# A change to a kernel

A Trainium2 kernel in raw Bass for eight cores. Each change is traced through the code before it is run; then its result is given, and at the end why.

## The inputs

From the reference program:

~~~python
D_MODEL = 1024
BATCH = 4
SEQ = 8192
DEPTH = 2
A_WIDTH = D_MODEL // 2
CONV_WIDTH = 3
B_WIDTH = D_MODEL // 2
POOL_WINDOWS = (2, 4, 8, 16)
B_GROUPS = len(POOL_WINDOWS)
B_GROUP_DIM = B_WIDTH // B_GROUPS
EVEN_IN = 4 * A_WIDTH + 2 * B_WIDTH
EVEN_MIX = A_WIDTH + B_WIDTH
C_WIDTH = D_MODEL
C_HEADS = 8
C_HEAD_DIM = C_WIDTH // C_HEADS
CHUNK = 128
ODD_IN = 3 * C_WIDTH
N_EVEN = (DEPTH + 1) // 2
N_ODD = DEPTH // 2
EPS = 1e-6
def setup_inputs(seed: int = 0) -> dict:
    key = jax.random.key(seed)
    ks = jax.random.split(key, 16)
    f32 = jnp.float32
    nrm = lambda k, shape, s: jax.random.normal(k, shape, f32) * s
    return {
        "x": nrm(ks[0], (BATCH, SEQ, D_MODEL), 1.0),
        "pre_norm": 1.0 + nrm(ks[1], (DEPTH, D_MODEL), 0.05),
        "post_norm": 1.0 + nrm(ks[2], (DEPTH, D_MODEL), 0.05),
        "even_w_in": nrm(ks[3], (N_EVEN, D_MODEL, EVEN_IN), D_MODEL ** -0.5),
        "even_conv_w": nrm(ks[4], (N_EVEN, CONV_WIDTH, A_WIDTH), CONV_WIDTH ** -0.5),
        "even_pool_w": nrm(ks[5], (N_EVEN, B_GROUPS, B_GROUP_DIM, B_GROUP_DIM), B_GROUP_DIM ** -0.5),
        "even_pool_scale": 1.0 + nrm(ks[6], (N_EVEN, B_WIDTH), 0.1),
        "even_w_out": nrm(ks[7], (N_EVEN, EVEN_MIX, D_MODEL), EVEN_MIX ** -0.5),
        "odd_w_in": nrm(ks[8], (N_ODD, D_MODEL, ODD_IN), D_MODEL ** -0.5),
        "odd_ln_g": 1.0 + nrm(ks[9], (N_ODD, C_WIDTH), 0.05),
        "odd_ln_b": nrm(ks[10], (N_ODD, C_WIDTH), 0.02),
        "odd_w_s": nrm(ks[11], (N_ODD, C_HEADS, CHUNK, CHUNK), CHUNK ** -0.5),
        "odd_b_s": 1.0 + nrm(ks[12], (N_ODD, C_HEADS, CHUNK), 0.1),
        "odd_w_out": nrm(ks[13], (N_ODD, C_WIDTH, D_MODEL), C_WIDTH ** -0.5),
    }
~~~

## The kernel

This version passes the check below. Parts that the changes do not touch are left out, as marked.

~~~python
import numpy as np
import concourse.bass as bass
import concourse.mybir as mybir
from concourse.bass_utils import run_bass_kernel_spmd
from contextlib import ExitStack
F32 = mybir.dt.float32
BF16 = mybir.dt.bfloat16
AF = mybir.ActivationFunctionType
ALU = mybir.AluOpType
NCORES = 8
D = 1024
T = 512
NT = 8
NB = 2 * NT
HAL = 16
EPS = 1e-6
RD = 1.0 / 32
NA = 112
NA2 = 384
RING = 6
NPE = 2
def layer_of(k):
    return 0 if k < NT else 1
def _order():
    st = [("ldp", 0, 0), ("ldp", 0, 1), ("ldp", 0, 2), ("ldp", 0, 3), ("ldp", -1, 0),
          ("sq", 0, 0), ("var", 0, 0), ("w0", 0, 0), ("sq", 0, 1), ("var", 0, 1), ("pre", 0, 0), ("sq", 0, 2), ("var", 0, 2),
          ("pre", 0, 1), ("tr", 0, 0), ("w0", 0, 1), ("sq", 0, 3), ("var", 0, 3), ("tr", 0, 1), ("pre", 0, 2),
          ("pre", 0, 3), ("tr", 0, 2), ("tr", 0, 3), ("wx", 0, 0), ("plw", 0, 0), ("w0", 0, 3),
          ("sq", -1, 0), ("var", -1, 0), ("pre", -1, 0), ("w0", 0, 4), ("w0", 0, 2), ("wx", 0, 1), ("w0", 0, 6), ("w0", 0, 7)]
    for k in range(NB):
        p, n = k - 1, k + 1
        last = n == NB
        def nxt(*kinds):
            return [] if last else [(kind, n, i) for kind, i in kinds]
        def prv(*kinds):
            return [] if p < 0 else [(kind, p, i) for kind, i in kinds]
        head = []
        if k >= 2:
            head += [("st", k - 2, 3)]
        head += nxt(("ldp", 2), ("ldp", 3))
        mid1 = prv(("st", 0), ("ldr", 2))
        mid2 = prv(("st", 1), ("ldr", 3))
        mid2 += [("ldr", k, 0), ("ldr", k, 1)]
        if k + 2 < NB:
            mid2 += [("ldp", k + 2, 0), ("ldp", k + 2, 1)]
        mid3 = prv(("st", 2))
        if k == 1:
            head = [("ldr", 0, 0), ("ldr", 0, 1), ("ldp", 2, 0), ("ldp", 2, 1), ("ldp", 2, 2), ("ldp", 2, 3)]
        def out(u):
            return prv(("out", u), ("pvar", u))
        if k == 0:
            st += [("A", 0, 0), ("tr", -1, 0), ("fold", 0, 0), ("ldp", 1, 0), ("ldp", 1, 1), ("w0", 0, 5), ("wx", 0, 2)]
            st += [("A", 0, 1), ("A", -1, 0), ("A", -1, 1), ("conv", 0, 0), ("conv", 0, 1), ("w0", 0, 9), ("w0", 0, 10)]
            st += [("B", -1, 0), ("B", 0, 0), ("ldp", 1, 2), ("ldp", 1, 3), ("fold", 0, 1)]
            st += [("sq", 1, 0), ("var", 1, 0), ("sq", 1, 1), ("var", 1, 1), ("w0", 0, 8), ("wx", 0, 3), ("w0", 0, 11)]
            st += [("A", 0, 2), ("A", -1, 2), ("pre", 1, 0), ("pre", 1, 1), ("conv", 0, 2), ("B", -1, 1), ("B", 0, 1)]
            st += [("fold", 0, 2), ("sq", 1, 2), ("var", 1, 2), ("sq", 1, 3), ("var", 1, 3), ("wout0", 0, 0)]
            st += [("A", 0, 3), ("A", -1, 3), ("pre", 1, 2), ("pre", 1, 3), ("tr", 1, 0), ("tr", 1, 1), ("B", -1, 2), ("fold", 0, 3)]
            st += [("tr", 1, 2), ("tr", 1, 3), ("conv", 0, 3)]
            st += [("B", 0, 2), ("B", -1, 3), ("B", 0, 3)]
        elif layer_of(k) == 0:
            st += head
            st += [("A", k, 0)] + nxt(("sq", 0), ("sq", 1))
            st += [("B", k, 0)] + prv(("out", 0)) + nxt(("ssum", 0), ("var", 0)) + prv(("pvar", 0)) + [("conv", k, 0)]
            st += prv(("pst", 0)) + mid1
            st += [("A", k, 1)] + nxt(("pre", 0), ("pre", 1)) + [("conv", k, 1)]
            st += prv(("out", 1), ("pvar", 1)) + nxt(("sq", 2)) + prv(("pst", 1)) + mid2
            if k == 2:
                st += [("mask", 2, 0)]
            if k == NT - 1:
                st += [("wuz", k, h) for h in range(3)]
            st += [("B", k, 1)] + nxt(("sq", 3), ("tr", 0))
            st += [("A", k, 2)] + nxt(("ssum", 1), ("var", 1), ("tr", 1))
            st += prv(("out", 2), ("pvar", 2)) + [("conv", k, 2)] + [("setup1", 2, 0), ("setup2", 2, 0)] * (k == 2)
            st += prv(("pst", 2)) + mid3 + nxt(("pre", 2), ("pre", 3)) + [("B", k, 2)]
            if k == NT - 1:
                st += [("wuz", k, h) for h in range(3, 6)]
            st += [("A", k, 3)] + nxt(("tr", 2), ("tr", 3), ("gm", 0))
            st += prv(("out", 3), ("pvar", 3)) + [("conv", k, 3)] + prv(("pst", 3)) + [("B", k, 3)]
            if k == 2:
                st += [("wv", 2, 0)]
# ... lines 82 to 120 left out
ORDER = _order()
def _numbered(kinds):
    return {s: n + 1 for n, s in enumerate(s for s in ORDER if s[0] in kinds)}
def build_nc():
    TOK = NT * T
# ... lines 126 to 130 left out
    cst2_d = dt("cst2", [128, NA2], F32, kind="ExternalInput").ap()
    gpo_d = dt("gpo", [128, 2 * D], F32, kind="ExternalInput").ap()
# ... lines 133 to 143 left out
    with es:
        def sb(name, shape, dtype):
            return es.enter_context(nc.sbuf_tensor(name, shape, dtype))
        def ps(name, shape, dtype):
            return es.enter_context(nc.psum_tensor(name, shape, dtype))
        def sem(name):
            return es.enter_context(nc.semaphore(name))
# ... lines 151 to 155 left out
        hT = [sb(f"hT{i}", [128, 8, T], BF16) for i in range(2)]
# ... lines 157 to 167 left out
        tmpv, tmph = tmpa, tmps
        edge = sb("edge", [128, 4 * HAL], F32)
        vbuf = sb("vbuf", [128, 4, D], BF16)
        tmpo = [sb(f"tmpo{i}", [128, D], F32) for i in range(2)]
        gpo = sb("gpo_sb", [128, 2, D], F32)
        cst = sb("cstA", [128, NA], F32)
        cst2 = sb("cst2_sb", [128, NA2], F32)
        onesf = sb("onesf", [128, 128], F32)
        cterm = sb("cterm", [128, 8, 128], F32)
        wsT = sb("wsT_bf", [128, 8, 128], BF16)
        plw = sb("plw_bf", [128, 4, 128], BF16)
        identb = sb("identb", [128, 128], BF16)
        small = sb("small", [128, 354], F32)
        psG = [ps(f"psG{i}", [128, 2 * 512], F32) for i in range(3)]
        psO = ps("psO", [128, D], F32)
        s_cst, s_id, s_wst, s_bsb, s_plw, s_gpo = [
            sem(n) for n in ("cst_in", "ident_in", "wst_in", "bsb_in", "plw_in", "gpo_in")]
        s_ld = [sem(f"ring_in{i}") for i in range(RING)]
        s_st = [sem(f"stored{i}") for i in range(RING)]
        s_w0 = [sem(f"w0_{i}_in") for i in range(12)]
        s_wo = [sem(f"wout{i}_in") for i in range(2)]
        s_wv = sem("wv_in")
        s_wxp = [sem(f"wxp{j}_in") for j in range(4)]
        s_wz = [sem(f"wz{h}_in") for h in range(8)]
        g_eps, s_half, s_warm, s_ones, s_zero, s_rcnt, s_ident, s_masked, s_rows, s_cterm = [
            sem(n) for n in ("pool_eps", "half_done", "warm_done", "ones_done", "zeroed", "rcnt_done", "ident_done", "masked", "rowsums", "cterm_done")]
        p_tr, p_ch, p_ss, p_fold, p_v, p_sv, p_out = [
            sem(n) for n in ("pe_tr", "pe_chunk", "pe_ss", "pe_fold", "pe_v", "pe_sv", "pe_out")]
        a_table, a_sq, a_xs, a_fold, a_xa, a_za, a_xp, a_zp, a_vn, a_zh, a_po = [
            sem(n) for n in ("act_table", "act_sq", "act_xs", "act_fold", "act_xa", "act_za", "act_xp", "act_zp", "act_vn", "act_zh", "act_po")]
        d_var, d_xs, d_hT, d_halo, d_h, d_g, d_c1, d_c2, d_xh, d_sum, d_pool, d_edge, d_yb, d_bn, d_agg, \
            d_lnv, d_nm, d_sv, d_uz, d_pv, d_to, d_pg, d_tr, d_gm = [
                sem(n) for n in ("dve_var", "dve_xs", "dve_hT", "dve_halo", "dve_h", "dve_g", "dve_c1", "dve_c2",
                                 "dve_xh", "dve_sum", "dve_pool", "dve_edge", "dve_yb", "dve_bn", "dve_agg",
                                 "dve_lnv", "dve_nm", "dve_sv", "dve_uz", "dve_pv", "dve_to", "dve_pg", "dve_tr", "dve_gm")]
        g_r, g_c0, g_ya, g_lr, g_yh, g_pr, g_add = [
            sem(n) for n in ("pool_r", "pool_c0", "pool_ya", "pool_lr", "pool_yh", "pool_pr", "pool_add")]
        block = es.enter_context(nc.Block())
        cwc = lambda j, i: cst[:, 16 + j * 3 + i:17 + j * 3 + i]
# ... lines 207 to 233 left out
        nHT = {s: n + (n >= nTr["tr", 0, 3]) for s, n in nTr.items()}
        parts = {"A": ("xa", "gc", "za", "gb"), "B": ("xp", "zp"), "fold": ("f0", "f1"), "V": ("v0", "v1"), "H": ("z", "u"),
                 "S": ("s",), "tr": ("t",), "ssum": ("q",), "setup1": ("r0", "r1")}
# ... lines 237 to 244 left out
        number = {q: n for n, q in enumerate(units)}
        def bank(s, part):
            n = number[s, part] % 6
            return psG[n // 2][:, (n % 2) * 512:(n % 2 + 1) * 512]
# ... lines 249 to 255 left out
        for s in ORDER:
            if s[0] == "st":
                r = use["ldr", s[1], s[2]] % RING
                out_of[r] += 2 if s == ("st", NB - 1, 3) else 1
                stored[s] = (s_st[r], 16 * out_of[r])
        def pso(k, u):
            return psO[:, :] if k < NB - 1 or u == 3 else psG[u][:, :]
        @block.sync
        def _(e):
            def ring_free(s):
                n = use[s] - RING
                if n < 0:
                    return
                kind, k, u = uses[n]
                if kind == "ldp":
                    e.wait_ge(a_xs, nPre["pre", k, u])
                    if k < 1:
                        e.wait_ge(d_xs, nPre["pre", k, u])
                else:
                    e.wait_ge(*stored["st", k, u])
            for s in ORDER:
                kind, k, u = s
                if kind in ("ldp", "ldr"):
                    ti = max(k, 0) % NT
                    rows = HAL if k < 0 else 128
                    src = xh_d if k < 0 else (x_d if layer_of(k) == 0 else x1_d)[ti * T + u * 128:ti * T + u * 128 + 128, :]
                    ring_free(s)
                    if layer_of(k) == 1:
                        e.wait_ge(*stored["st", k - NT, u])
                    if s == ("ldp", 1, 0):
                        e.wait_ge(s_w0[4], 16)
                    if s == ("ldp", 1, 2):
                        e.wait_ge(s_w0[7], 16)
                    if parts_of(s) == 1:
                        e.dma_start(out=row(kind, k, u)[0:rows, :], in_=src).then_inc(loaded(kind, k, u)[0], 16)
                    else:
                        for a in range(4):
                            e.dma_start(out=row(kind, k, u)[32 * a:32 * a + 32, :].rearrange("j (g e) -> j g e", g=4),
                                        in_=src[:, 256 * a:256 * a + 256].rearrange("(g j) e -> j g e", j=32)
                                        ).then_inc(loaded(kind, k, u)[0], 16)
                    if s == ("ldp", 0, 0):
                        e.dma_start(out=cst[:, :], in_=cst_d[:, :]).then_inc(s_cst, 16)
                    if s == ("ldp", 0, 1):
                        e.dma_start(out=cst2[:, :], in_=cst2_d[:, :]).then_inc(s_id, 16)
                    if s == ("ldp", 1, 3):
                        e.wait_ge(s_w0[11], 16)
                        e.dma_start(out=gpo[:, :, :], in_=gpo_d.rearrange("p (l d) -> p l d", l=2)).then_inc(s_gpo, 16)
                    if s == ("ldp", 2, 3):
                        e.dma_start(out=wm, in_=wst_d[:, :]).then_inc(s_wst, 16)
                        e.dma_start(out=cterm[:, :, :], in_=bsb_d.rearrange("p (h t) -> p h t", h=8)).then_inc(s_bsb, 16)
                elif kind == "st":
                    ti = k % NT
                    dst = (x1_d if layer_of(k) == 0 else out_d)[ti * T + u * 128:ti * T + u * 128 + 128, :]
                    if k < NB - 1:
                        e.wait_ge(g_add, nOut["out", k, u])
                    elif u == 3:
                        for eh in range(2):
                            e.wait_ge(d_to, nOut["out", k, u] + eh)
                            e.dma_start(out=dst[:, eh * 512:(eh + 1) * 512],
                                        in_=row("ldr", k, u)[:, eh * 512:(eh + 1) * 512]).then_inc(stored[s][0], 16)
                        continue
                    else:
                        e.wait_ge(d_to, nOut["out", k, u])
# ... lines 319 to 322 left out
        def _(e):
            def bank_free(s, part):
                n = number[s, part] - 6
                if n >= 0:
                    released(*units[n])
            def released(q, part):
                if part == "ha" or part == "gc":
                    e.wait_ge(d_h, nA[q])
# ... lines 331 to 353 left out
                    e.wait_ge(d_sv, nS[q])
                elif part == "t":
                    e.wait_ge(d_hT, nHT[q])
                elif part == "q":
                    e.wait_ge(d_var, nSum1["var", q[1], q[2]])
                elif part == "r0":
                    e.wait_ge(s_cterm, 4)
                elif part == "r1":
                    e.wait_ge(s_cterm, 8)
            def chunk(slot, dst, rhs, ready=None):
                for dk in range(8):
                    if ready is not None:
                        rows_ready(ready, dk)
                    i = e.matmul(out=dst, lhsT=Win[:, slot, dk, :], rhs=rhs[:, dk, :], start=(dk == 0), stop=(dk == 7))
                return i
            def rows_ready(k, dk):
                if k >= NPE:
                    e.wait_ge(d_gm, 8 * (k - NPE) + dk + 1)
                elif dk == 0:
                    e.wait_ge(d_hT, nHT["tr", k, 3] - (k == 0))
                elif dk == 4 and k == 0:
                    e.wait_ge(d_hT, nHT["tr", 0, 3])
            def warm(n):
                for _ in range(n):
                    e.matmul(out=psO[:, 0:512], lhsT=vbuf[:, 0, 0:128], rhs=vbuf[:, 0, 0:512], start=True, stop=True)
            e.wait_ge(s_warm, 1)
            for s in ORDER:
                kind, k, j = s
                if kind == "tr" and k < NPE:
                    if k == 0:
                        warm((14, 4, 4, 4)[j])
                    if k == 0 and j == 0:
                        e.wait_ge(s_ident, 1)
                    rows = HAL if k < 0 else 128
                    xi = xs[(nXs["sq", k, j] - 1) % 4]
                    dst = bank(s, "t").bitcast(BF16)
                    e.wait_ge(a_xs, nPre["pre", k, j])
                    if k < 1:
                        e.wait_ge(d_xs, nPre["pre", k, j])
                    bank_free(s, "t")
                    for dk in range(8):
                        i = e.transpose(out=dst[:, dk * 128:dk * 128 + rows], in_=xi[0:rows, dk * 128:(dk + 1) * 128],
                                        identity=identb[0:rows, 0:rows])
                    i.then_inc(p_tr, 1)
                elif kind in ("A", "B") and k < 0:
                    e.wait_ge(d_hT, nHT["tr", -1, 0])
                    if kind == "A":
                        bank_free(s, "ha")
                        e.wait_ge(s_w0[3 * j], 16)
                        chunk(6 * j, bank(s, "ha")[:, 0:HAL], hTh)
                        chunk(6 * j + 1, bank(s, "ha")[:, HAL:2 * HAL], hTh).then_inc(p_ch, 1)
                    else:
                        bank_free(s, "xp")
                        e.wait_ge(a_fold, 2 * j + 2)
                        chunk(6 * j + 4, bank(s, "xp")[:, 0:HAL], hTh).then_inc(p_ch, 1)
                elif kind in ("A", "B"):
                    if s == ("A", 0, 0):
                        warm(3)
                    for i, part in enumerate(parts[kind]):
                        if k == 0 and i % 2 == 0:
                            e.wait_ge(s_w0[3 * j + (2 if kind == "B" else i // 2)], 16)
                        bank_free(s, part)
                        chunk(6 * j + (4 if kind == "B" else 0) + i, bank(s, part), hT[par(k)],
                              k if s == ("A", k, 0) and i == 0 else None).then_inc(p_ch, 1)
                elif kind == "ssum":
                    e.wait_ge(a_sq, nSq["sq", k, 2 * j + 1])
                    bank_free(s, "q")
                    e.matmul(out=bank(s, "q")[:, 0:8], lhsT=blk, rhs=c_ss(k, 8 * j, 8 * j + 8), start=True,
                             stop=True).then_inc(p_ss, 1)
                elif kind == "fold":
                    e.wait_ge(s_plw, 16)
                    e.wait_ge(s_wxp[j], 16)
                    for dk in range(8):
                        part = f"f{dk // 4}"
                        if dk % 4 == 0:
                            bank_free(s, part)
                        i = e.matmul(out=bank(s, part)[:, dk % 4 * 128:dk % 4 * 128 + 128],
                                     lhsT=wxp[:, j, dk * 128:(dk + 1) * 128], rhs=plw[:, j, :], start=True, stop=True)
                        if dk % 4 == 3:
                            i.then_inc(p_fold, 1)
                elif kind == "V":
                    if nV[s] == 1:
                        e.wait_ge(s_wv, 64)
                    for eh in range(2):
                        part = f"v{eh}"
                        bank_free(s, part)
                        for dk in range(8):
                            if j == 0 and eh == 0:
# ... lines 442 to 445 left out
                elif kind == "H":
                    if k == NT:
                        e.wait_ge(s_wz[j], 16)
                    for i, part in enumerate(("z", "u")):
                        bank_free(s, part)
                        chunk(2 * j + i, bank(s, part), hT[par(k)]).then_inc(p_ch, 1)
                elif kind == "S":
                    bank_free(s, "s")
# ... lines 454 to 465 left out
                elif kind == "out":
# ... lines 467 to 477 left out
                    if k in (0, NT):
                        e.wait_ge(s_wo[l], 64)
                    for eh in range(2):
                        for ck in range(8):
# ... lines 482 to 486 left out
        @block.scalar
        def _(e):
            e.wait_ge(s_zero, 1)
            e.activation(out=small[:, 281:282], in_=small[:, 280:281], func=AF.Square).then_inc(a_table, 1)
            for s in ORDER:
                kind, k, j = s
                if kind == "sq":
                    rows = HAL if k < 0 else 128
                    e.wait_ge(*loaded("ldp", k, j))
                    q = next((q for q in nXs if nXs[q] == nXs[s] - 4), None)
                    if q is not None and q[1] < NPE:
                        e.wait_ge(p_tr, nTr["tr", q[1], q[2]])
                    elif q is not None:
                        e.wait_ge(d_tr, nTr["tr", q[1], q[2]] - 4 * NPE - 1)
                    if k >= NPE:
                        for g in range(4):
# ... lines 503 to 525 left out
                elif kind == "fold":
                    for half in range(2):
                        e.wait_ge(p_fold, 2 * j + 1 + half)
                        e.activation(out=Win[:, 6 * j + 4, 4 * half:4 * half + 4, :].rearrange("p k n -> p (k n)"),
                                     in_=bank(s, f"f{half}"), func=AF.Copy).then_inc(a_fold, 1)
                elif kind == "A" and k < 0:
                    e.wait_ge(p_ch, nCh[s, "ha"])
                    if nA[s] > 2:
                        e.wait_ge(d_h, nA[s] - 2)
                    e.activation(out=tmpa[nA[s] % 2][:, 0:2], in_=bank(s, "ha")[:, HAL - 2:HAL],
                                 func=AF.Copy).then_inc(a_xa, 1)
                elif kind == "A":
                    e.wait_ge(p_ch, nCh[s, "xa"])
                    if nA[s] > 2:
                        e.wait_ge(d_h, nA[s] - 2)
                    e.activation(out=tmpa[nA[s] % 2][:, :], in_=bank(s, "xa"), func=AF.Copy).then_inc(a_xa, 1)
                    e.wait_ge(p_ch, nCh[s, "za"])
                    if realA[s] > 2:
                        e.wait_ge(g_ya, realA[s] - 2)
                    e.activation(out=tmps[realA[s] % 2][:, :], in_=bank(s, "za"), func=AF.Silu).then_inc(a_za, 1)
                elif kind == "B" and k < 0:
                    e.wait_ge(p_ch, nCh[s, "xp"])
                    e.activation(out=xpbuf[j][:, 0:HAL], in_=bank(s, "xp")[:, 0:HAL], func=AF.Copy).then_inc(a_xp, 1)
                elif kind == "B":
                    e.wait_ge(p_ch, nCh[s, "xp"])
                    if k > 0:
                        e.wait_ge(d_xh, realB["B", k - 1, j])
                    e.activation(out=xpbuf[j][:, HAL:HAL + T], in_=bank(s, "xp"), func=AF.Copy).then_inc(a_xp, 1)
                    e.wait_ge(p_ch, nCh[s, "zp"])
                    if realB[s] > 2:
                        e.wait_ge(d_yb, realB[s] - 2)
                    e.activation(out=tmpz[realB[s] % 2][:, :], in_=bank(s, "zp"), func=AF.Silu).then_inc(a_zp, 1)
                elif kind == "vn":
                    e.wait_ge(d_nm, nV["V", k, j])
# ... lines 560 to 565 left out
                elif kind == "H":
                    e.wait_ge(p_ch, nCh[s, "z"])
                    if nH[s] > 2:
                        e.wait_ge(g_yh, nH[s] - 2)
                    else:
                        e.wait_ge(g_ya, len(realA))
                    e.activation(out=tmph[nH[s] % 2][:, :], in_=bank(s, "z"), func=AF.Silu).then_inc(a_zh, 1)
                elif kind == "out":
                    e.wait_ge(p_out, nOut[s])
# ... lines 575 to 590 left out
        def _(e):
            nSum = 0
            e.wait_ge(s_cst, 16)
            e.wait_ge(s_zero, 1)
            e.reciprocal(out=small[:, 282:346], in_=cst[:, 48:112]).then_inc(s_rcnt, 1)
            for s in ORDER:
                kind, k, j = s
                l = layer_of(k)
                if kind == "var" and k >= NPE:
                    lo, hi = vcols(k, j)
                    e.wait_ge(p_ss, 2 * (k - NPE) + j + 1)
                    e.tensor_scalar(out=c_var(k, lo, hi), in0=bank(("ssum", k, j), "q")[:, 0:8], scalar1=EPS,
                                    scalar2=None, op0=ALU.add).then_inc(d_var, 1)
                elif kind == "pre" and k < 1:
                    rows = HAL if k < 0 else 128
                    xi = xs[(nXs["sq", k, j] - 1) % 4]
                    e.wait_ge(g_r, nVar[var_of(k, j)])
                    e.tensor_scalar(out=xi.rearrange("p (c a i) -> p a c i", c=8, a=4)[0:rows, 2:4],
                                    in0=row("ldp", k, j).rearrange("p (a c i) -> p a c i", a=4, c=8)[0:rows, 2:4],
                                    scalar1=c_r(k, j, j + 1)[0:rows, :], scalar2=None, op0=ALU.mult).then_inc(d_xs, 1)
                    if s == ("pre", 0, 0):
                        e.wait_ge(s_id, 16)
                        e.tensor_copy(out=identb[:, :], in_=identf).then_inc(s_ident, 1)
                elif kind == "tr" and k >= NPE:
                    e.wait_ge(a_xs, nPre["pre", k, j])
                    if k >= 2 and j == 0:
                        e.wait_ge(p_ch, last_chunk[k - 2])
                    e.transpose(out=hT[par(k)][:, :, j * 128:(j + 1) * 128],
                                in_=xs[(nXs["sq", k, j] - 1) % 4].rearrange("p (c t) -> p c t", c=8)).then_inc(d_tr, 1)
                elif kind == "gm":
                    e.wait_ge(d_tr, 4 * (k - NPE + 1))
                    for c in range(8):
                        e.tensor_scalar(out=hT[par(k)][:, c, :], in0=hT[par(k)][:, c, :],
                                        scalar1=cst[:, l * 8 + c:l * 8 + c + 1], scalar2=None,
                                        op0=ALU.mult).then_inc(d_gm, 1)
                elif kind == "tr":
# ... lines 627 to 630 left out
                    if s == ("tr", 0, 3):
                        for c in (0, 4):
                            e.tensor_tensor(out=dst[:, c:c + 4, :],
                                            in0=src.rearrange("p (k t) -> p k t", k=8)[:, c:c + 4, 0:rows],
                                            in1=cst[:, l * 8 + c:l * 8 + c + 4].unsqueeze(2).to_broadcast([128, 4, rows]),
                                            op=ALU.mult).then_inc(d_hT, 1)
                        continue
                    e.tensor_tensor(out=dst, in0=src.rearrange("p (k t) -> p k t", k=8)[:, :, 0:rows],
                                    in1=cst[:, l * 8:(l + 1) * 8].unsqueeze(2).to_broadcast([128, 8, rows]),
                                    op=ALU.mult).then_inc(d_hT, 1)
                elif kind == "A" and k < 0:
                    e.wait_ge(a_xa, nA[s])
                    e.tensor_tensor(out=hbuf[j][:, 0:2], in0=bank(s, "ha")[:, 2 * HAL - 2:2 * HAL],
                                    in1=tmpa[nA[s] % 2][:, 0:2], op=ALU.mult).then_inc(d_h, 1)
                elif kind == "A":
                    b = realA[s] % 2
                    e.wait_ge(a_xa, nA[s])
                    e.wait_ge(p_ch, nCh[s, "gc"])
                    if k > 0:
                        e.wait_ge(g_c0, realA["A", k - 1, j])
# ... lines 651 to 654 left out
                    e.wait_ge(a_za, realA[s])
                    e.wait_ge(p_ch, nCh[s, "gb"])
                    e.tensor_tensor(out=tmps[b][:, :], in0=bank(s, "gb"), in1=tmps[b][:, :],
                                    op=ALU.mult).then_inc(d_g, 1)
# ... lines 659 to 707 left out
                elif kind == "V":
                    for eh in range(2):
                        e.wait_ge(p_v, 2 * nV[s] - 1 + eh)
                        e.bn_stats(out=c_ln(k, j, eh * 6, eh * 6 + 6), in_=bank(s, f"v{eh}")).then_inc(d_bn, 1)
                    e.wait_ge(d_bn, 2 * nV[s])
                    e.bn_aggr(out=c_ln(k, j, 12, 14), in_=c_ln(k, j, 0, 12)).then_inc(d_agg, 1)
# ... lines 714 to 720 left out
                elif kind == "H":
                    b = nH[s] % 2
                    e.wait_ge(p_ch, nCh[s, "u"])
                    e.wait_ge(a_zh, nH[s])
                    e.tensor_tensor(out=tmph[b][:, :], in0=bank(s, "u"), in1=tmph[b][:, :],
                                    op=ALU.mult).then_inc(d_uz, 1)
                elif kind == "S":
                    b = nS[s] % 2
                    e.wait_ge(p_sv, nS[s])
                    if nS[s] == 1:
                        e.wait_ge(s_cterm, 8)
                    if nS[s] > 2:
                        e.wait_ge(g_yh, nS[s] - 2)
                    e.scalar_tensor_tensor(out=tmpv[b][:, :].rearrange("p (c t) -> p c t", c=4),
                                           in0=bank(s, "s").rearrange("p (c t) -> p c t", c=4), scalar=lngc(j),
                                           in1=cterm[:, j, :].unsqueeze(1).to_broadcast([128, 4, 128]), op0=ALU.mult,
                                           op1=ALU.add).then_inc(d_sv, 1)
                elif kind == "mask":
                    wmh = wm.rearrange("p (h t) -> p h t", h=8)
                    e.wait_ge(s_wst, 16)
                    e.tensor_tensor(out=wmh, in0=wmh, in1=maskv.unsqueeze(1).to_broadcast([128, 8, 128]),
                                    op=ALU.mult).then_inc(s_masked, 1)
                    e.wait_ge(s_masked, 1)
                    e.tensor_copy(out=wsT[:, :, :], in_=wmh).then_inc(s_masked, 1)
                elif kind == "setup2":
                    e.wait_ge(s_bsb, 16)
                    for h in range(8):
                        e.wait_ge(s_rows, 1 + h // 4)
                        rs = bank(("setup1", 2, 0), f"r{h // 4}")
                        e.scalar_tensor_tensor(out=cterm[:, h, :], in0=rs[:, (h % 4) * 128:(h % 4 + 1) * 128],
                                               scalar=lnbc(h), in1=cterm[:, h, :], op0=ALU.mult,
                                               op1=ALU.add).then_inc(s_cterm, 1)
                elif kind == "pvar" and k == NB - 1 and j == 3:
                    n = nOut["out", k, j]
                    tmp = tmpo[n % 2]
# ... lines 756 to 778 left out
                elif kind == "pg":
# ... lines 780 to 783 left out
                    else:
                        e.wait_ge(d_to, n - 2)
                    e.tensor_tensor(out=tmpo[n % 2][:, :], in0=pso(k, j), in1=gpo[:, l, :],
                                    op=ALU.mult).then_inc(d_pg, 1)
                elif kind == "pst" and k == NB - 1:
                    n = nOut["out", k, j]
                    x_in = row("ldr", k, j)
                    e.wait_ge(*loaded("ldr", k, j))
                    e.wait_ge(d_pg, j + 1)
                    e.wait_ge(g_pr, n)
                    e.scalar_tensor_tensor(out=x_in[:, :], in0=tmpo[n % 2][:, :], scalar=c_pr(k, j), in1=x_in[:, :],
                                           op0=ALU.mult, op1=ALU.add).then_inc(d_to, 1)
                elif kind == "pst":
                    n = nOut["out", k, j]
                    e.wait_ge(g_pr, n)
                    if n == 1:
                        e.wait_ge(s_gpo, 16)
                    e.scalar_tensor_tensor(out=tmpo[n % 2][:, :], in0=pso(k, j), scalar=c_pr(k, j), in1=gpo[:, l, :],
                                           op0=ALU.mult, op1=ALU.mult).then_inc(d_to, 1)
        @block.gpsimd
        def _(e):
            e.memset(ap=small[:, 0:282], constant=0.0).then_inc(s_zero, 1)
            e.memset(ap=neghalf(8), constant=-0.5).then_inc(s_half, 1)
            e.memset(ap=vbuf[:, 0, 0:512], constant=0.0).then_inc(s_warm, 1)
            e.wait_ge(s_half, 1)
            for s in ORDER:
                kind, k, j = s
                if kind == "w0":
                    n = j // 3 * 5 + 2 * (j % 3)
                    if j == 0:
                        e.wait_ge(*loaded("ldp", 0, 1))
                    if j % 3 == 2:
                        e.dma_start(out=Win[:, 2 * j + 1, :, :], in_=win0_d[n, :, :, :]).then_inc(s_w0[j], 16)
                    else:
                        e.dma_start(out=Win[:, 2 * j:2 * j + 2, :, :], in_=win0_d[n:n + 2, :, :, :].rearrange(
                            "s p k n -> p s k n")).then_inc(s_w0[j], 16)
                elif kind == "wx":
                    e.dma_start(out=wxp[:, j, :], in_=wxp_d[j, :, :]).then_inc(s_wxp[j], 16)
                elif kind == "plw":
                    e.dma_start(out=plw[:, :, :], in_=plw_d[:, :, :]).then_inc(s_plw, 16)
                    e.memset(ap=onesf[:, :], constant=1.0).then_inc(s_ones, 1)
                elif kind == "var":
                    lo, hi = vcols(k, j)
                    if k < NPE:
                        e.wait_ge(a_sq, nSq["sq", k, hi - 1])
                        e.tensor_scalar(out=c_var(k, lo, hi), in0=c_ss(k, lo, hi), scalar1=EPS, scalar2=0.0,
                                        op0=ALU.add, op1=ALU.add).then_inc(g_eps, 1)
                        e.wait_ge(g_eps, nVar[s])
                    else:
                        e.wait_ge(d_var, nSum1["var", k, j])
                    e.tensor_tensor(out=c_r(k, lo, hi), in0=c_var(k, lo, hi), in1=neghalf(hi - lo),
                                    op=ALU.pow).then_inc(g_r, 1)
# ... lines 836 to 870 left out
                elif kind == "wout0":
                    for q in range(4):
                        e.dma_start(out=Wout0[:, 2 * q:2 * q + 2, :],
                                    in_=wout_d[0][q * 256:(q + 1) * 256, :].rearrange(
                                        "(k p) n -> p k n", p=128)).then_inc(s_wo[0], 16)
                elif kind == "wv":
                    e.wait_ge(s_masked, 2)
# ... lines 878 to 883 left out
                elif kind == "wuz":
                    q = ("A", k, j // 3) if j % 3 < 2 else ("B", k, j // 3)
                    e.wait_ge(p_ch, nCh[q, parts[q[0]][(2 * j + 1) % 6 % 4]])
                    e.dma_start(out=Win[:, 2 * j:2 * j + 2, :, :], in_=winz_d[2 * j:2 * j + 2, :, :, :].rearrange(
                        "s p k n -> p s k n")).then_inc(s_wz[j], 16)
                elif kind == "wout1":
                    e.wait_ge(p_ch, nCh[("B", NT - 1, 3), "zp"])
                    e.dma_start(out=Wout[1][:, 2 * j:2 * j + 2, :],
                                in_=wout_d[1][j * 256:(j + 1) * 256, :].rearrange(
                                    "(k p) n -> p k n", p=128)).then_inc(s_wo[1], 16)
    return nc
def _host_consts(core, pre_norm, post_norm, conv_w, pool_scale, ln_g, ln_b):
    c = np.zeros((128, NA), np.float32)
    for l in range(2):
# ... lines 898 to 906 left out
    return c
def _host_consts2():
    c = np.zeros((128, NA2), np.float32)
    c[:, 0:128] = np.eye(128, dtype=np.float32)
    s = np.arange(128)
    c[:, 128:256] = (s[:, None] <= s[None, :]).astype(np.float32)
    c[:, 256:384] = (s[:, None] % 32 == s[None, :] % 32).astype(np.float32)
    return c
def _chunks(w, order):
    c = w.reshape(8, 128, w.shape[1] // 128, 128).transpose(2, 1, 0, 3)
    return np.ascontiguousarray(c[order])
PLACES = np.arange(D).reshape(4, 8, 32).transpose(1, 0, 2).reshape(D)
_NC_CACHE = {}
def kernel(**inputs):
# ... lines 921 to 925 left out
    TOK = NT * T
    gpo = np.ascontiguousarray(np.broadcast_to(a["post_norm"].reshape(1, 2 * D), (128, 2 * D)))
    w0, w1 = a["even_w_in"][0][PLACES], a["odd_w_in"][0][PLACES]
# ... lines 929 to 956 left out
~~~

## The check

Each version is built for the chip and then run in the instruction-level simulator with its race detector on. The run must end, and the outputs must be finite and agree with the reference within bounds. A version can fail by a data race, a semaphore race, a deadlock, NaN or inf, wrong values, a read of memory that it has not written, or a refusal by the build. The simulator fills memory that was never written with NaN and refuses most reads of bytes that still belong to an earlier tile.

## Change 1, to the kernel above

~~~diff
--- before.py
+++ after.py
@@ -26,7 +26,8 @@
           ("sq", 0, 0), ("var", 0, 0), ("w0", 0, 0), ("sq", 0, 1), ("var", 0, 1), ("pre", 0, 0), ("sq", 0, 2), ("var", 0, 2),
           ("pre", 0, 1), ("tr", 0, 0), ("w0", 0, 1), ("sq", 0, 3), ("var", 0, 3), ("tr", 0, 1), ("pre", 0, 2),
           ("pre", 0, 3), ("tr", 0, 2), ("tr", 0, 3), ("wx", 0, 0), ("plw", 0, 0), ("w0", 0, 3),
-          ("sq", -1, 0), ("var", -1, 0), ("pre", -1, 0), ("w0", 0, 4), ("w0", 0, 2), ("wx", 0, 1), ("w0", 0, 6), ("w0", 0, 7)]
+          ("sq", -1, 0), ("var", -1, 0), ("pre", -1, 0), ("w0", 0, 4), ("w0", 0, 2), ("wx", 0, 1), ("w0", 0, 6), ("w0", 0, 7),
+          ("w0", 0, 5), ("wx", 0, 2), ("w0", 0, 9), ("w0", 0, 10), ("w0", 0, 8), ("wx", 0, 3), ("w0", 0, 11)]
     for k in range(NB):
         p, n = k - 1, k + 1
         last = n == NB
@@ -49,15 +50,24 @@
         def out(u):
             return prv(("out", u), ("pvar", u))
         if k == 0:
-            st += [("A", 0, 0), ("tr", -1, 0), ("fold", 0, 0), ("ldp", 1, 0), ("ldp", 1, 1), ("w0", 0, 5), ("wx", 0, 2)]
-            st += [("A", 0, 1), ("A", -1, 0), ("A", -1, 1), ("conv", 0, 0), ("conv", 0, 1), ("w0", 0, 9), ("w0", 0, 10)]
+            st += [("A", 0, 0), ("tr", -1, 0), ("fold", 0, 0), ("ldp", 1, 0), ("ldp", 1, 1)]
+            st += [("A", 0, 1), ("A", -1, 0), ("A", -1, 1), ("conv", 0, 0), ("conv", 0, 1)]
             st += [("B", -1, 0), ("B", 0, 0), ("ldp", 1, 2), ("ldp", 1, 3), ("fold", 0, 1)]
-            st += [("sq", 1, 0), ("var", 1, 0), ("sq", 1, 1), ("var", 1, 1), ("w0", 0, 8), ("wx", 0, 3), ("w0", 0, 11)]
+            st += [("sq", 1, 0), ("var", 1, 0), ("sq", 1, 1), ("var", 1, 1), ("wout0", 0, 0)]
             st += [("A", 0, 2), ("A", -1, 2), ("pre", 1, 0), ("pre", 1, 1), ("conv", 0, 2), ("B", -1, 1), ("B", 0, 1)]
-            st += [("fold", 0, 2), ("sq", 1, 2), ("var", 1, 2), ("sq", 1, 3), ("var", 1, 3), ("wout0", 0, 0)]
+            st += [("fold", 0, 2), ("sq", 1, 2), ("var", 1, 2), ("sq", 1, 3), ("var", 1, 3)]
             st += [("A", 0, 3), ("A", -1, 3), ("pre", 1, 2), ("pre", 1, 3), ("tr", 1, 0), ("tr", 1, 1), ("B", -1, 2), ("fold", 0, 3)]
             st += [("tr", 1, 2), ("tr", 1, 3), ("conv", 0, 3)]
             st += [("B", 0, 2), ("B", -1, 3), ("B", 0, 3)]
+        elif k == 1:
+            st += head
+            st += [("A", k, 0), ("B", k, 0), ("out", p, 0), ("pvar", p, 0), ("conv", k, 0), ("pst", p, 0)] + mid1
+            st += [("A", k, 1)] + nxt(("sq", 0), ("sq", 1)) + [("conv", k, 1), ("out", p, 1), ("pvar", p, 1)]
+            st += [("pst", p, 1)] + mid2 + [("B", k, 1)] + nxt(("ssum", 0), ("var", 0), ("sq", 2))
+            st += [("A", k, 2)] + nxt(("pre", 0), ("pre", 1), ("sq", 3)) + [("out", p, 2), ("pvar", p, 2), ("conv", k, 2)]
+            st += [("pst", p, 2)] + mid3 + nxt(("tr", 0), ("ssum", 1), ("var", 1)) + [("B", k, 2)]
+            st += nxt(("tr", 1)) + [("A", k, 3)] + nxt(("pre", 2), ("pre", 3), ("tr", 2), ("tr", 3), ("gm", 0))
+            st += [("out", p, 3), ("pvar", p, 3), ("conv", k, 3), ("pst", p, 3), ("B", k, 3)]
         elif layer_of(k) == 0:
             st += head
             st += [("A", k, 0)] + nxt(("sq", 0), ("sq", 1))
@@ -180,8 +190,9 @@
         small = sb("small", [128, 354], F32)
         psG = [ps(f"psG{i}", [128, 2 * 512], F32) for i in range(3)]
         psO = ps("psO", [128, D], F32)
-        s_cst, s_id, s_wst, s_bsb, s_plw, s_gpo = [
-            sem(n) for n in ("cst_in", "ident_in", "wst_in", "bsb_in", "plw_in", "gpo_in")]
+        s_cst, s_id, s_blk, s_wst, s_bsb, s_plw = [
+            sem(n) for n in ("cst_in", "ident_in", "blk_in", "wst_in", "bsb_in", "plw_in")]
+        s_gpo = [sem(f"gpo{l}_in") for l in range(2)]
         s_ld = [sem(f"ring_in{i}") for i in range(RING)]
         s_st = [sem(f"stored{i}") for i in range(RING)]
         s_w0 = [sem(f"w0_{i}_in") for i in range(12)]
@@ -283,9 +294,9 @@
                     if layer_of(k) == 1:
                         e.wait_ge(*stored["st", k - NT, u])
                     if s == ("ldp", 1, 0):
-                        e.wait_ge(s_w0[4], 16)
+                        e.wait_ge(s_w0[7], 16)
                     if s == ("ldp", 1, 2):
-                        e.wait_ge(s_w0[7], 16)
+                        e.wait_ge(s_w0[9], 16)
                     if parts_of(s) == 1:
                         e.dma_start(out=row(kind, k, u)[0:rows, :], in_=src).then_inc(loaded(kind, k, u)[0], 16)
                     else:
@@ -293,13 +304,15 @@
                             e.dma_start(out=row(kind, k, u)[32 * a:32 * a + 32, :].rearrange("j (g e) -> j g e", g=4),
                                         in_=src[:, 256 * a:256 * a + 256].rearrange("(g j) e -> j g e", j=32)
                                         ).then_inc(loaded(kind, k, u)[0], 16)
-                    if s == ("ldp", 0, 0):
+                    if s == ("ldp", 0, 1):
                         e.dma_start(out=cst[:, :], in_=cst_d[:, :]).then_inc(s_cst, 16)
-                    if s == ("ldp", 0, 1):
-                        e.dma_start(out=cst2[:, :], in_=cst2_d[:, :]).then_inc(s_id, 16)
+                        e.dma_start(out=cst2[:, 0:128], in_=cst2_d[:, 0:128]).then_inc(s_id, 16)
                     if s == ("ldp", 1, 3):
-                        e.wait_ge(s_w0[11], 16)
-                        e.dma_start(out=gpo[:, :, :], in_=gpo_d.rearrange("p (l d) -> p l d", l=2)).then_inc(s_gpo, 16)
+                        e.dma_start(out=cst2[:, 128:384], in_=cst2_d[:, 128:384]).then_inc(s_blk, 16)
+                        e.wait_ge(s_wo[0], 64)
+                        e.dma_start(out=gpo[:, 0, :], in_=gpo_d[:, 0:D]).then_inc(s_gpo[0], 16)
+                    if s == ("ldp", 3, 3):
+                        e.dma_start(out=gpo[:, 1, :], in_=gpo_d[:, D:2 * D]).then_inc(s_gpo[1], 16)
                     if s == ("ldp", 2, 3):
                         e.dma_start(out=wm, in_=wst_d[:, :]).then_inc(s_wst, 16)
                         e.dma_start(out=cterm[:, :, :], in_=bsb_d.rearrange("p (h t) -> p h t", h=8)).then_inc(s_bsb, 16)
@@ -366,6 +379,13 @@
                         rows_ready(ready, dk)
                     i = e.matmul(out=dst, lhsT=Win[:, slot, dk, :], rhs=rhs[:, dk, :], start=(dk == 0), stop=(dk == 7))
                 return i
+            def first_half(pair):
+                e.wait_ge(d_hT, nHT["tr", 0, 1])
+                e.wait_ge(s_w0[pair], 16)
+                for i in (2 * pair, 2 * pair + 1):
+                    part = parts["A"][i]
+                    bank_free(("A", 0, 0), part)
+                    chunk(i, bank(("A", 0, 0), part)[:, 0:256], hT[0][:, :, 0:256])
             def rows_ready(k, dk):
                 if k >= NPE:
                     e.wait_ge(d_gm, 8 * (k - NPE) + dk + 1)
@@ -381,7 +401,9 @@
                 kind, k, j = s
                 if kind == "tr" and k < NPE:
                     if k == 0:
-                        warm((14, 4, 4, 4)[j])
+                        warm((14, 4, 4, 0)[j])
+                    if k == 0 and j == 3:
+                        first_half(0)
                     if k == 0 and j == 0:
                         e.wait_ge(s_ident, 1)
                     rows = HAL if k < 0 else 128
@@ -395,6 +417,8 @@
                         i = e.transpose(out=dst[:, dk * 128:dk * 128 + rows], in_=xi[0:rows, dk * 128:(dk + 1) * 128],
                                         identity=identb[0:rows, 0:rows])
                     i.then_inc(p_tr, 1)
+                    if k == 0 and j == 3:
+                        first_half(1)
                 elif kind in ("A", "B") and k < 0:
                     e.wait_ge(d_hT, nHT["tr", -1, 0])
                     if kind == "A":
@@ -408,7 +432,10 @@
                         chunk(6 * j + 4, bank(s, "xp")[:, 0:HAL], hTh).then_inc(p_ch, 1)
                 elif kind in ("A", "B"):
                     if s == ("A", 0, 0):
-                        warm(3)
+                        for i, part in enumerate(parts["A"]):
+                            chunk(i, bank(s, part)[:, 256:512], hT[0][:, :, 256:512],
+                                  0 if i == 0 else None).then_inc(p_ch, 1)
+                        continue
                     for i, part in enumerate(parts[kind]):
                         if k == 0 and i % 2 == 0:
                             e.wait_ge(s_w0[3 * j + (2 if kind == "B" else i // 2)], 16)
@@ -416,6 +443,8 @@
                         chunk(6 * j + (4 if kind == "B" else 0) + i, bank(s, part), hT[par(k)],
                               k if s == ("A", k, 0) and i == 0 else None).then_inc(p_ch, 1)
                 elif kind == "ssum":
+                    if k == NPE and j == 0:
+                        e.wait_ge(s_blk, 16)
                     e.wait_ge(a_sq, nSq["sq", k, 2 * j + 1])
                     bank_free(s, "q")
                     e.matmul(out=bank(s, "q")[:, 0:8], lhsT=blk, rhs=c_ss(k, 8 * j, 8 * j + 8), start=True,
@@ -737,6 +766,7 @@
                                            op1=ALU.add).then_inc(d_sv, 1)
                 elif kind == "mask":
                     wmh = wm.rearrange("p (h t) -> p h t", h=8)
+                    e.wait_ge(s_blk, 16)
                     e.wait_ge(s_wst, 16)
                     e.tensor_tensor(out=wmh, in0=wmh, in1=maskv.unsqueeze(1).to_broadcast([128, 8, 128]),
                                     op=ALU.mult).then_inc(s_masked, 1)
@@ -796,8 +826,8 @@
                 elif kind == "pst":
                     n = nOut["out", k, j]
                     e.wait_ge(g_pr, n)
-                    if n == 1:
-                        e.wait_ge(s_gpo, 16)
+                    if j == 0 and k in (0, NT):
+                        e.wait_ge(s_gpo[l], 16)
                     e.scalar_tensor_tensor(out=tmpo[n % 2][:, :], in0=pso(k, j), scalar=c_pr(k, j), in1=gpo[:, l, :],
                                            op0=ALU.mult, op1=ALU.mult).then_inc(d_to, 1)
         @block.gpsimd
~~~

### Trace

1. Hunks, in order.
 - `_order` prologue: w0 5, 9, 10, 8, 11 and wx 2, 3 join the opening list.
 - k == 0: those entries leave it, and `("wout0", 0, 0)` moves up behind `("var", 1, 1)`. A new branch for k == 1 shifts sq, ssum, var, pre, tr and gm of tile 2.
 - Semaphores: new `s_blk`; `s_gpo` becomes a list of two.
 - Sync: the waits before ldp(1,0) and ldp(1,2) become w0 7 and w0 9; cst moves after ldp(0,1); cst2 loads in two parts; gpo loads in two halves.
 - PE: `first_half`, fewer `warm` calls, a split A(0,0), and a wait on `s_blk` in ssum.
 - DVE: mask waits on `s_blk`; pst waits on `s_gpo[l]`.

2. PSUM banks of the early A chunk. `number` follows ORDER, taken mod 6. tr(0,0..3) take units 0 to 3. A(0,0) follows, because tr(-1,0) stands after it, so xa=4, gc=5, za=6 (bank 0), gb=7 (bank 1). `first_half(0)` runs before tr(0,3) and writes banks 4 and 5, where `n = number - 6` is negative. `first_half(1)` writes banks 0 and 1, where `released` for part "t" waits on `d_hT` of tr(0,0) and tr(0,1). DVE has then finished reading both banks. tr(0,3) itself uses bank 3. No collision.

3. Are the accumulation bits safe when a bank is filled in two halves? Columns 0:256 run dk 0..7 with start at dk 0 and finish. Only later does the group on 256:512 start. The Trainium skill (PSUM page) says the first matmul's flag clears bits over the whole bank but leaves data. The first half's sums are complete by then, and no later matmul adds to them. Groups xa and gc lie in different banks, so nothing is left half open.

4. Operands of the halves. `e.wait_ge(d_hT, nHT["tr", 0, 1])` waits for 2, so columns 0:256 of tile 0 are written. DVE may be writing 256:384 meanwhile, which is disjoint. Weights: pair 0 waits `s_w0[0]` (slots 0, 1) and pair 1 waits `s_w0[1]` (slots 2, 3), matching `Win[:, 2*j:2*j+2]`. The second half passes `ready=0`: at dk 0 it waits nHT(tr 0,3) - 1 = 5 - 1 = 4, and at dk 4 it waits 5. The two DVE increments cover c 0..3 and c 4..7. The remaining three parts follow on the same PE queue, after those waits.
 The assignment of `hT[0]` to tile 0 rests on `par`, which is left out; the k >= 2 code reuses `hT[par(k)]` against `last_chunk[k - 2]`, consistent with a two-way alternation.

5. Does `p_ch` still count right? `first_half` increments nothing; the A(0,0) branch puts one `then_inc(p_ch, 1)` on the last matmul of each of four parts, then `continue`s. That is four, as before. The first-half matmuls come earlier on the PE, whose matmuls complete in program order by the skill's TensorE page, so an xa reader sees both halves.

6. Can the PE stall for good at `first_half(0)`? It needs DVE tr(0,1), which needs p_tr 2, issued earlier. DVE reaches it after pre(0,0) and pre(0,1); besides its opening wait on `s_zero`, scalar needs only rows and g_r. The w0 DMAs 0 and 1 are issued early by gpsimd. No cycle.

7. Constants. DVE opens with `e.wait_ge(s_cst, 16)`; cst arrives after ldp(0,1) with no wait in front on sync, so it merely comes later. `identf` is copied behind `s_id`, which now covers columns 0:128; `_host_consts2` puts the identity there, the mask in 128:256 and the block matrix in 256:384. The views themselves are in lines left out.
 Mask reading: DVE waits `s_blk`. Block matrix: the first ssum is (2,0), since tiles 0 and 1 have none, and there `k == NPE and j == 0` waits. Every later ssum follows on the PE.

8. gpo. Layer 0: pst(0,0) is the first pst on DVE and waits `s_gpo[0]`. Layer 1: pst(8,0) has k == NT, j == 0 and waits `s_gpo[1]`; the printed uses at k = 15 come later on DVE. The second load hangs on ldp(3,3), which the head of k = 2 contains through `nxt(("ldp", 2), ("ldp", 3))`. Each semaphore has one DMA and a wait of 16, so no mixed increments.

9. Sync now blocks at ldp(1,3) on `e.wait_ge(s_wo[0], 64)`: four DMAs of 16, exactly 64. gpsimd reaches wout0 after conv(0,0), conv(0,1), var(1,0), var(1,1). Those need rows ldp(1,0) and ldp(1,1), already issued, and tile 0's weights. Nothing there needs sync beyond ldp(1,3). ldp(1,0) waits w0 7 and ldp(1,2) waits w0 9, both issued in the prologue after var(-1,0), which needs only ldp(-1,0). It drains.
 wout0 itself is issued without a wait, earlier than before; where `Wout0` lies is in lines left out.

10. Moved weights: w0 5, 8, 9, 10, 11 fill slots 11, 17, 18-19, 20-21, 23, once each, and their readers wait on their own `s_w0[j]`. fold(0,2) and fold(0,3) wait `s_wxp[j]`. Earlier issue only fills fresh slots.

11. k == 1 row ring, by hand: ldp 0,0..3 and -1 are uses 0-4, ldp(1,·) 5-8, ldr(0,0), ldr(0,1) 9, 10, ldp(2,·) 11-14, ldr(0,2) 15, ldr(0,3) 16, ldr(1,0) 17, ldr(1,1) 18, ldp(3,0) 19, ldp(3,1) 20. Use 19 waits pre(2,2) and use 20 waits pre(2,3), which now stand late. Before those, scalar needs var(2,1) and out(0,2). gpsimd's adds for tile 0 need ldr(0,2) and ldr(0,3), both issued before ldr(1,0). Stores st(0,2) are delayed, but nothing needed for pre(2,3) waits on them.

12. k == 1 inner order. sq(2,0), sq(2,1) precede ssum(2,0); var(2,0) follows; sq(2,2), then pre(2,0), pre(2,1), sq(2,3), tr(2,0), ssum(2,1), var(2,1), tr(2,1), pre(2,2), pre(2,3), tr 2, tr 3, gm. Every producer precedes its consumer in the shared ORDER. Buffer xs: sq(2,0) is number 10 and waits the transpose of number 6, sq(1,0), done in k = 0; sq(2,3) waits tr(1,3). tr(2,0) writes `hT[par(2)]` after `last_chunk[0]`. The q bank of ssum is freed by `d_var` right after. conv, out, pvar, pst and B keep their relative order, so the tmp and psO waits keep their meaning.

13. Weighing. No fault followed from the printed lines. The riskiest new access is the half-width A(0,0) matmul into banks 0 and 1, closed by `bank_free` on `d_hT` together with the wait on tr(0,1). What remains is the unseen placement of `Wout0` under the earlier load. The forecast is that the version passes.

Verdict before the run: it passes the check (chance of passing: 89 in 100).

### Result

The version passed the check.

## Why change 1 passed

A near version failed with a semaphore race:

~~~text
SemaphoreRace: SP (I-66) waits for semaphore $132 wout0_in >= 32, which can be met by Pool (I-10186) (incremented it to 16), Pool (I-10187) (incremented it to 32) and also by Pool (I-10188) (incremented it to 48), Pool (I-10189) (incremented it to 64): on hardware the wait may pass after either.
~~~

From that version to this one:

~~~diff
--- before.py
+++ after.py
@@ -310,5 +310,5 @@
                     if s == ("ldp", 1, 3):
                         e.dma_start(out=cst2[:, 128:384], in_=cst2_d[:, 128:384]).then_inc(s_blk, 16)
-                        e.wait_ge(s_wo[0], 32)
+                        e.wait_ge(s_wo[0], 64)
                         e.dma_start(out=gpo[:, 0, :], in_=gpo_d[:, 0:D]).then_inc(s_gpo[0], 16)
                     if s == ("ldp", 3, 3):
~~~

The easiest place to break was sync's new wait before the first half of `gpo` is loaded. `wout0` issues four DMAs in `for q in range(4)`, and each does `.then_inc(s_wo[0], 16)` on the one semaphore, with nothing between them. The total is 4 x 16 = 64, so `e.wait_ge(s_wo[0], 64)` can be met only when all four increments have landed.

The near version differs in that line alone: it had `e.wait_ge(s_wo[0], 32)`. Its message says the wait "can be met by" I-10186 and I-10187 and "also by" I-10188 and I-10189. With four unordered DMAs in flight, a count of 32 does not say which have landed. The rule comes from the message. The Trainium skill's DMA page supports it: only the full count means the data has landed, and in-flight DMAs sharing a semaphore can fill each other's count.

The split `A(0, 0)` holds separately. `first_half` waits on `nHT["tr", 0, 1]`, on `s_w0[pair]` and on `bank_free`. The second half's `start=(dk == 0)` comes after the first half's sums are finished, so clearing the bank's bits leaves that data as it is.

On a chip. No chip run of this version is shown, and a pass in the simulator leaves that open.

The trace in hindsight. Step 9 decided it: "four DMAs of 16, exactly 64" is the line that separates this version from the near one, though the step used it for the drain and did not say that a partial count would race. Steps 2 to 5 close the split chunk with correct banks (4, 5, 0, 1), a correct `p_ch` count of four and the threshold 5 - 1 = 4. Recounting step 11's ring uses 0 to 20 agrees with the order. One clause of step 9 is too narrow: `var(-1,0)` does not need "only ldp(-1,0)". It waits for scalar's `sq(-1,0)`, the fifth use of the four `xs` buffers, which waits on `p_tr` for `tr(0,0)`; that chain needs only sync's opening loads, so the step's conclusion that it drains stands. Step 4 rested on the unprinted `par`, and steps 9 and 13 left the place of `Wout0` open; the pass settles both for the simulator only.

To carry over. When a change adds a wait on a semaphore that several unordered DMAs increment, add up all their increments that are not ordered after the wait and check that the wait asks for the full total of these.
